# A change to a kernel

A Trainium2 kernel in raw Bass. Each change is traced through the code before it is run; then its result is given, and at the end why.

## The inputs

From the reference program:

~~~python
D_MODEL = 1024
BATCH = 1
SEQ = 512
DEPTH = 2
DEC_BATCH = 1
DEC_SEQ = 32
PAST_LEN = 256
CHUNK = 64
QBLK = 128
RBLK = 16
N_AB = (DEPTH + 1) // 2
N_CD = DEPTH // 2
A_HEADS = 4
A_DK = 128
A_DV = 128
B_HEADS = 4
B_DK = 64
B_DV = 128
B_GATE_RANK = 16
B_GATE_NORM = 16.0
C_HEADS = 8
C_HD = 64
D_HEADS = 8
D_KV_HEADS = 2
D_HD = 64
IDX_HEADS = 4
IDX_DIM = 64
IDX_TOPK_MAX = 256
IDX_SCALE = (IDX_DIM ** -0.5) * (IDX_HEADS ** -0.5)
FFN_HIDDEN = ((8 * D_MODEL // 3 + 255) // 256) * 256
AB_SIZES = (A_HEADS * A_DK, A_HEADS * A_DK, A_HEADS * A_DV, A_HEADS * A_DV,
            B_HEADS * B_DK, B_HEADS * B_DK, B_HEADS * B_DV, B_HEADS * B_DV, B_GATE_RANK)
AB_IN = sum(AB_SIZES)
AB_MIX = A_HEADS * A_DV + B_HEADS * B_DV
CD_SIZES = (C_HEADS * C_HD, C_HEADS * C_HD, C_HEADS * C_HD, C_HEADS,
            D_HEADS * D_HD, D_KV_HEADS * D_HD, D_KV_HEADS * D_HD, IDX_HEADS * IDX_DIM, IDX_DIM, IDX_HEADS)
CD_IN = sum(CD_SIZES)
F32 = jnp.float32
def setup_inputs(seed: int = 0) -> dict:
    key = jax.random.key(seed)
    ks = iter(jax.random.split(key, 32))
    def nrm(shape, scale=1.0, offset=0.0):
        return offset + scale * jax.random.normal(next(ks), shape, dtype=F32)
    return {
        'x_prompt': nrm((BATCH, SEQ, D_MODEL)),
        'x_sample': nrm((DEC_BATCH, DEC_SEQ, D_MODEL)),
        'state_hgrn': nrm((N_AB, DEC_BATCH, A_HEADS, A_DK, A_DV), 0.5),
        'state_gla': nrm((N_AB, DEC_BATCH, B_HEADS, B_DK, B_DV), 1.0),
        'cache_fox_k': nrm((N_CD, DEC_BATCH, PAST_LEN, C_HEADS, C_HD)),
        'cache_fox_v': nrm((N_CD, DEC_BATCH, PAST_LEN, C_HEADS, C_HD)),
        'cache_fox_logf': jax.nn.log_sigmoid(nrm((N_CD, DEC_BATCH, PAST_LEN, C_HEADS), 0.5, 2.0)),
        'cache_dsa_k': nrm((N_CD, DEC_BATCH, PAST_LEN, D_KV_HEADS, D_HD)),
        'cache_dsa_v': nrm((N_CD, DEC_BATCH, PAST_LEN, D_KV_HEADS, D_HD)),
        'cache_dsa_ik': nrm((N_CD, DEC_BATCH, PAST_LEN, IDX_DIM)),
        'norm_mix': nrm((DEPTH, D_MODEL), 0.05, 1.0),
        'norm_ffn': nrm((DEPTH, D_MODEL), 0.05, 1.0),
        'norm_final': nrm((D_MODEL,), 0.05, 1.0),
        'ab_w_in': nrm((N_AB, D_MODEL, AB_IN), D_MODEL ** -0.5),
        'ab_w_out': nrm((N_AB, AB_MIX, D_MODEL), AB_MIX ** -0.5),
        'hgrn_lb_logits': nrm((N_AB + 1, A_HEADS * A_DK), 0.5),
        'hgrn_gnorm': nrm((N_AB, A_DV), 0.05, 1.0),
        'gla_w_gk': nrm((N_AB, B_GATE_RANK, B_HEADS * B_DK), B_GATE_RANK ** -0.5),
        'gla_b_gk': nrm((N_AB, B_HEADS * B_DK), 0.1),
        'gla_gnorm': nrm((N_AB, B_DV), 0.05, 1.0),
        'cd_w_in': nrm((N_CD, D_MODEL, CD_IN), D_MODEL ** -0.5),
        'cd_w_out': nrm((N_CD, CD_MIX, D_MODEL), CD_MIX ** -0.5),
        'fox_f_bias': nrm((N_CD, C_HEADS), 0.1, 2.0),
        'ffn_w_in': nrm((DEPTH, D_MODEL, 2 * FFN_HIDDEN), D_MODEL ** -0.5),
        'ffn_w_out': nrm((DEPTH, FFN_HIDDEN, D_MODEL), FFN_HIDDEN ** -0.5),
    }
def setup_inputs(seed=0):
    import zlib
    import numpy as np
    out = dict(_drawn_inputs(seed))
    spreads = {}
    factors = {}
    for name, (base, spread) in spreads.items():
        noise = np.random.default_rng([zlib.crc32(name.encode()), seed]).standard_normal(out[name].shape)
        drawn = base * np.exp(spread * noise) if base else spread * noise
        out[name] = __import__('jax').numpy.asarray(drawn.astype(out[name].dtype))
    for name, factor in factors.items():
        out[name] = (out[name] * factor).astype(out[name].dtype)
    return out
~~~

## The kernel

This version passes the check below. Parts that the changes do not touch are left out, as marked.

~~~python
from contextlib import ExitStack
import concourse.bass as bass
from concourse import mybir
ALU = mybir.AluOpType
ACT = mybir.ActivationFunctionType
F32 = mybir.dt.float32
F32R = mybir.dt.float32r
BF16 = mybir.dt.bfloat16
U32 = mybir.dt.uint32
AX_X = mybir.AxisListType.X
P = 128
SLOTS = 4
LEAD = 2
class Chain:
    def __init__(self, eng, sem):
        self.eng, self.sem, self.n = eng, sem, 0
    def add(self, ins):
# ... lines 18 to 23 left out
def build(nc, I, O):
    D = I["x_prompt"].shape[2]
    TP = I["x_prompt"].shape[1]
    TS = I["x_sample"].shape[1]
    T = TP + TS
    KT = D // P
    NT = TP // P
    HALF = T // 2
    AH, ADK, ADV = I["state_hgrn"].shape[2:]
    BH, BDK, BDV = I["state_gla"].shape[2:]
    PAST, CH, HD = I["cache_fox_k"].shape[2:]
    DKV = I["cache_dsa_k"].shape[3]
    IDX = I["cache_dsa_ik"].shape[3]
    RANK = I["gla_w_gk"].shape[1]
# ... lines 38 to 40 left out
    BLK = 32
    MID = BLK // 2 - 1
    NB = TP // BLK
# ... lines 44 to 70 left out
    OFG = DKV * HD + 4 * IDX + IDX + 4
    TBW = OFG + CH
# ... lines 73 to 82 left out
    C_LR = len(plan)
# ... lines 84 to 102 left out
    C_BV = len(plan)
# ... lines 104 to 110 left out
        for e, c0 in enumerate([AG + i * P] if kind == "a" else [BG + 2 * i * P, BG + (2 * i + 1) * P]):
# ... lines 112 to 126 left out
    C_M1 = len(plan)
# ... lines 128 to 134 left out
    for t in range(4):
        if t == 2:
            C_CV = len(plan)
# ... lines 138 to 162 left out
    use = [0] * SLOTS
# ... lines 164 to 171 left out
    jof = {key: j for j, key in enumerate(order)}
    for c0 in (0, C_BV, C_M1, C_CV):
        for c in range(c0 + 1, c0 + 4):
            jof[c] = jof[c0]
    with ExitStack() as ctx:
        def sb(name, shape, dt=F32):
            return ctx.enter_context(nc.sbuf_tensor(name, shape, dt))
        sems = {}
        def sem(name):
            if name not in sems:
                sems[name] = ctx.enter_context(nc.semaphore(name))
            return sems[name]
        xT = sb("xT", [P, KT, T])
        xh, xl = sb("x_hi", [P, KT, T], F32R), sb("x_lo", [P, KT, T], F32R)
        o_at = nc.sbuf_base
        oh, ol = sb("o_hi", [P, KT, T], F32R), sb("o_lo", [P, KT, T], F32R)
# ... lines 188 to 196 stand in the diff
        par = sb("par", [P, 52])
        small = sb("small", [P, 112])
        AR = 17408
        arena = sb("arena", [P, AR])
        ps = ctx.enter_context(nc.psum_tensor("ps", [P, 8, 512], F32))
# ... lines 202 to 206 left out
        raw_landed = [sem(f"raw_landed{s}") for s in range(SLOTS)]
        hi_done, lo_done, chunk_done = sem("hi_done"), sem("lo_done"), sem("chunk_done")
        job_done = sem("job_done")
        pair_free = [sem("pair_free0"), sem("pair_free1")]
        dve_s, act_s, pe_s, pool_s = sem("dve_s"), sem("act_s"), sem("pe_s"), sem("pool_s")
        s_par, s_const = sem("s_par"), sem("s_const")
        x_landed = [sem(f"x_landed{i}") for i in range(NT + 1)]
        xc_act, xc_dve, raw_hi, raw_lo = sem("x_copied_act"), sem("x_copied_dve"), sem("raw_x_hi"), sem("raw_x_lo")
# ... lines 215 to 221 stand in the diff
        o_hi, o_lo = sem("o_hi"), sem("o_lo")
        x_turned, y_turned, y_ready, y_scaled = sem("x_turned"), sem("y_turned"), sem("y_ready"), sem("y_scaled")
        s_out = sem("s_out")
        rows, prow = [], {}
        for names, src, n in [(("mix0", "mix1"), I["norm_mix"], 8), (("ffn0", "ffn1"), I["norm_ffn"], 8), (("final",), I["norm_final"], 8),
                              (("lb0", "lb1"), I["hgrn_lb_logits"], 4), (("ga",), I["hgrn_gnorm"], 1), (("gb",), I["gla_gnorm"], 1),
                              (("bgk",), I["gla_b_gk"], 2)]:
            at = sum(r[1] for r in rows)
            for j, name in enumerate(names):
                prow[name] = at + j * n
            src = src.rearrange("l (k p) -> (l k) p", p=P) if len(src.shape) == 2 else src.rearrange("(k p) -> k p", p=P)
            rows.append((src, n * len(names)))
        NPR = sum(r[1] for r in rows)
# ... lines 235 to 238 left out
        NG = rows[0][1]
# ... lines 240 to 243 left out
        par_in = arena[0:NPR - NG, 6000 + P:6000 + 2 * P]
# ... lines 245 to 251 left out
        rcol = sb("rcol", [P, NT + 1])[:, :]
# ... lines 253 to 262 left out
        def wait_done(eng, c, it=0):
            eng.wait_ge(chunk_done, c + 1 + 4 * it)
        def frees(c):
            return pair_free[jof[c] % 2]
        def wait_freed(eng, c, it=0):
# ... lines 268 to 274 left out
        val = area((NT + 1) * D).rearrange("p (i d) -> p i d", i=NT + 1)
# ... lines 276 to 278 left out
        s0h = area(AH * ADV).rearrange("p (h v) -> p h v", h=AH)
        s0g = area(BH // 2 * BDV).rearrange("p (h v) -> p h v", h=BH // 2)
        att = area(2 * T).rearrange("p (r t) -> p r t", r=2)
        gate = area(2 * T).rearrange("p (r t) -> p r t", r=2)
        ktm = area((NT + 1) * P).rearrange("p (i k) -> p i k", i=NT + 1)
        rst = area((NB + 1) * ADV).rearrange("p (n v) -> p n v", n=NB + 1)
# ... lines 285 to 290 stand in the diff
        smask = m0_only[:, BH * BDK + P:BH * BDK + P + T // 2].bitcast(BF16)
        cm = small[:, 1:25]
# ... lines 293 to 295 left out
        tx = sb("tx", [P, 2, 2])
        s_m0in, s_m0c, gk_done, u_act, u_dve = (sem(n) for n in ("m0_in", "m0_const", "gk_done", "unit_act", "unit_dve"))
        s_val, s_lb, gate_sig, q_decayed, state_final, att_parts = (sem(n) for n in (
            "val_done", "lb_done", "gate_sig", "q_decayed", "state_final", "att_parts"))
        r_kt, r_ktm, r_att, r_attm, r_w, r_r, r_intra, r_o, r_ors, r_tm, r_ot, m0_out = (sem(n) for n in (
# ... lines 301 to 353 left out
        SW = TBW - DKV * HD
        stage = x_area[:, PAST + 3 * T:PAST + 3 * T + (NT + 1) * SW].rearrange("p (i n) -> p i n", i=NT + 1)
        at = PAST + 3 * T + (NT + 1) * SW
# ... lines 357 to 364 left out
        fb = small[:, 49:49 + CH]
        s_m1in, s_m1c, c_turned, c_out, m1_out = (sem(n) for n in ("m1_in", "m1_const", "cache_turned", "cache_taken", "m1_out"))
        tb_out, i_turned, i_out, lf_biased, lf_abs, lf_ready, lf_turned, lf_out, cp_done = (sem(n) for n in (
            "tb_taken", "idx_turned", "idx_taken", "lf_biased", "lf_abs", "lf_ready", "lf_turned", "lf_taken", "cp_done"))
        sc_done, sc_relu, sc_acc, cv_out, k_turned, k_taken = (sem(n) for n in (
            "score_done", "score_relu", "score_added", "cv_taken", "k_turned", "k_taken"))
        at_m, at_l, at_mx, at_e, at_r, at_p, at_t, at_v, at_h, at_o = (sem(n) for n in (
            "att_masks", "att_logits", "att_max", "att_exp", "att_rec", "att_probs", "att_turned", "att_values",
            "att_hi", "att_lo"))
# ... lines 374 to 380 stand in the diff
        groups, pairs_end = [], []
        for d, t in OUT:
            groups += [(w, None) for w in range(2)] if t is None else pair_groups(t)
            pairs_end.append(len(groups) - 1)
        NX, NS = len(groups) // 2, len(groups) // 4
        ring = [2 * (jof[C_CQ[1]] % 2), 2 * (jof[C_CQ[1]] % 2) + 1, 4, 5, 2 * (jof[C_CV] % 2), 2 * (jof[C_CV] % 2) + 1]
# ... lines 387 to 395 left out
        hi_at = {2 * j: FILL[j] + SLOTS for j in range(len(FILL))}
        for j in range(4):
            hi_at[[s for s in range(2 * NS) if 4 * j + 3 in pieces(s, 0) + pieces(s, 1)][0]] = C_O1D + j
        assert len(hi_at) == 11 and [hi_at[s] for s in sorted(hi_at)] == list(range(FILL[0] + SLOTS, C_F[1]))
        fill_done, fill_free, o1_done, mb_ready = sem("fill_done"), sem("fill_free"), sem("o1_done"), sem("mb_ready")
# ... lines 401 to 403 left out
        @block.sync
        def _(sp):
# ... lines 406 to 411 stand in the diff
                    v = raw[parts, c % SLOTS, 0:shape[0] * shape[1]].rearrange("p (k n) -> p k n", k=shape[0])
                    v = v[:, sub, :] if isinstance(sub, slice) else v[:, sub[0], sub[1]]
                    sp.dma_start(v, src if at is None else at).then_inc(raw_landed[c % SLOTS], 16)
            def ffn_part(l, cb, itp, r0, n):
                with sp.Fori(0, n // 2) as i:
                    for k in range(4):
                        load(cb + k, itp + i, w_f1[l][:, :, bass.ds((i * 2 + k // 2 + r0) * P + (k % 2) * FH, P)])
                with sp.Fori(0, 2) as i:
# ... lines 420 to 449 left out
            for i in range(NT + 1):
# ... lines 451 to 454 left out
                dst = O["y_prompt"][0, i * P:(i + 1) * P, :] if i < NT else O["y_sample"][0]
# ... lines 456 to 460 left out
        def _(pool):
# ... lines 462 to 482 left out
            def low_rank_weights():
                pool.wait_ge(hi_done, C_LR + 1)
                ch.link(pool.memset(wg[:, :, RANK:BLK], 0.0))
                scale = par[:, prow["mix0"]:prow["mix0"] + KT].rearrange("p (k o) -> p k o", o=1).broadcast_to([P, KT, RANK])
# ... lines 487 to 491 left out
            def halves_lo(c):
                pool.wait_ge(hi_done, c + 1)
                pool.tensor_tensor(wl[:, c, 0:512], raw[:, c, 0:512], wh[:, c, 0:512].bitcast(F32), ALU.subtract)
                pool.tensor_tensor(wl[:, c, 512:], raw[:, c, 512:], wh[:, c, 512:].bitcast(F32), ALU.subtract).then_inc(lo_done, 1)
# ... lines 496 to 501 left out
            ch.add(pool.memset(smask[:, :], 1.0))
            ch.link(pool.memset(matt[:, :], 1.0))
            pool.memset(smask[:, 0:T:BLK], 0.0).then_inc(s_m0c, 1)
            ch.link(pool.affine_select(out=matt[:, :], in_=matt[:, :], compare_op=ALU.is_ge, fill=0.0, base=0,
                                       pattern=[[1, P]], channel_multiplier=-1))
# ... lines 507 to 514 stand in the diff
            ch.add(pool.memset(cp[0:96, :], 0.0))
            ch.add(pool.memset(sel[0:96], 0.0))
            ch.add(pool.memset(caus, 0.0))
            ch.add(pool.memset(ident4, 0.0))
# ... lines 519 to 543 left out
        def _(act):
# ... lines 545 to 556 left out
            def first_x():
# ... lines 558 to 569 left out
                def square(k):
                    if k >= 3:
                        act.wait_ge(s_acc, k - 2)
                    act.activation(acc if k == 0 else sq2[:, k % 2, :], xT[:, k, :], ACT.Square).then_inc(s_sq, 1)
                hi(0)
                x_copy(1)
                act.wait_ge(s_part, 2)
                act.wait_ge(xc_dve, 2)
# ... lines 578 to 580 left out
                for q in range(1, SLOTS):
                    hi(q)
                    x_copy(2 * q + 1)
                    x_hi(2 * q)
                    x_hi(2 * q + 1)
                    square(2 * q)
# ... lines 587 to 596 stand in the diff
                        ahead(C_BV + 1)
                    act.wait_ge(s_nt, k + 1)
                    act.activation(xh[:, k, :], ntmp[:, k % NR, :], ACT.Copy).then_inc(s_nh, 1)
            def rms(n, b=6):
                act.wait_ge(s_ss, n + 1)
                act.wait_ge(s_const, 3)
                if n == 4:
                    for m, i0, i1 in token_tiles:
                        ins = act.activation(rcol[0:m, i0:i1], ps[0:m, b, HALF + i0:HALF + i1], ACT.Sqrt, bias=eps_c[0:m], scale=1.0 / D)
# ... lines 606 to 628 left out
            def ffn_part(l, cb, itp, hx, n, last=False):
                with act.Fori(0, n // 2) as i:
                    it = itp + i
# ... lines 632 to 672 left out
            def decays(u):
                kind, a0, d0 = units[u][0], UA[u], UD[u]
                scale = 1.0 if kind == "a" else 1.0 / 16.0
# ... lines 676 to 701 left out
            def states(u):
                kind, i, hs, s0 = unit(u)
                act.wait_ge(state_final, 2 * (u + 1))
                for ko, kz, vc, hd in hs:
                    for out, n in (("p_", NB - 1), ("s_", NB)):
                        dst = O[out + "hgrn"][0, 0, hd] if kind == "a" else O[out + "gla"][0, 0, hd - AH]
                        act.dma_start(dst, rst[ko:ko + kz, n, :]).then_inc(m0_out, 16)
            def head_out(u, e):
# ... lines 710 to 718 left out
                for m, i0, i1 in token_tiles:
                    r = rss[e][0:m, i0:i1]
                    ins = act.activation(r, r, ACT.Sqrt, bias=eps_c[0:m], scale=1.0 / ADV)
                ins.then_inc(r_ors, 1)
            def head_hi(u, e):
# ... lines 724 to 754 stand in the diff
            ahead(C_BV)
# ... lines 756 to 766 stand in the diff
                    head_hi(u - 1, last(u - 1))
                if u + 1 < NU:
# ... lines 769 to 774 left out
                else:
                    out_gate(u, 0)
                    ahead(C_O0 + SLOTS - 1 - LEAD)
# ... lines 778 to 802 left out
            def out_tm(name, src):
                for pre, s, n in (("p_", src[:, 0:NT], TP), ("s_", src[0:TS, NT], TS)):
                    dst = O[pre + name][0, 0]
                    if len(dst.shape) == 3:
                        dst = dst.rearrange("t h n -> t (h n)")
                    if n == TP:
                        dst = dst.rearrange("(i p) n -> p i n", p=P)
                    act.dma_start(dst, s).then_inc(m1_out, 16)
            def attention():
# ... lines 812 to 866 left out
                for s in range(2 * NS + 1):
# ... lines 868 to 878 left out
                    if s == 0:
                        act.wait_ge(cv_out, NT)
                        wait_freed(act, C_CV)
                        out_tm("fox_v", cv)
                    elif s == KEYS_AT[NT]:
                        act.wait_ge(k_taken, NT + 1)
                        out_tm("fox_k", k_out)
# ... lines 886 to 901 stand in the diff
                act.activation(stage[0:m, i, :], ps[0:m, b, P:TBW], ACT.Copy, scale=rcol[0:m, i:i + 1]).then_inc(tb_out if i < NT else frees(C_M1), 1)
            ahead(C_CK[0])
            act.wait_ge(lf_biased, 2)
            for n, (m, i0, i1) in enumerate(token_tiles):
                a_ = lf_a[0:m, i0:i1]
                ch.link(act.activation(a_, lf_z[0:m, i0:i1], ACT.Abs))
                ch.link(act.activation(a_, a_, ACT.Exp, scale=-1.0))
# ... lines 909 to 914 left out
            for r, parts in enumerate([[(0, 0, P, iqT[:, 0]), (1, 0, P, iqT[:, 1])], [(0, 0, IDX, ikT), (1, IDX, P, ikT)]]):
                act.wait_ge(i_turned, r + 1)
                if r == 1:
                    act.wait_ge(lf_turned, 1)
                    for n0, b, o, m in ((0, 4, 2 * P, 2 * P), (2 * P, 6, 2 * P, 2 * P), (TP + PAST, 5, 2 * P + TS, TS)):
                        act.activation(lf[:, n0:n0 + m], ps[0:CH, b, o:o + m], ACT.Copy).then_inc(lf_out, 1)
                for n, p0, p1, dst in parts:
                    for b, n0, n1 in split:
                        act.activation(dst[p0:p1, n0:n1], ps[p0:p1, 4 + 2 * n + b, 0:n1 - n0], ACT.Copy).then_inc(i_out, 1)
# ... lines 924 to 932 left out
            take(C_CQ[1], qT[:, 1], 1.0 / 8.0)
            for c in range(C_CV, C_CV + 4):
# ... lines 935 to 945 stand in the diff
            attention()
            act.wait_ge(m1_out, 16 * 12)
# ... lines 948 to 961 left out
        def _(pe):
            PASSES = ((wh, 0), (wh, 1), (wl, 0))
            def wait_pair(j, jx=0):
                if j >= 2 or not isinstance(jx, int):
                    pe.wait_ge(pair_free[j % 2], j // 2 + jx)
# ... lines 967 to 987 left out
            def turn_in(q):
                pe.wait_ge(x_landed[q], 16)
                for k in (2 * q, 2 * q + 1):
                    if q > 0:
                        pe.wait_ge(*((xc_act, q) if k % 2 else (xc_dve, 1 if q == 1 else q + 1)))
                    for i in range(NT):
                        mm = pe.transpose(ps[:, k % 2, i * P:(i + 1) * P], x_in[:, i, k * P:(k + 1) * P], ident[:, :])
# ... lines 995 to 997 left out
            pe.transpose(ps[:, 2, 0:NG], gam_in, ident[0:NG, 0:NG]).then_inc(s_part, 1)
            turn_in(0)
            pe.wait_ge(x_landed[NT], 16)
            for k in range(KT):
                mm = pe.transpose(ps[:, 3, k * TS:(k + 1) * TS], xs_in[:, k * P:(k + 1) * P], ident[0:TS, 0:TS])
            mm.then_inc(x_turned, 1)
            keep_busy(2)
            def turn_params():
                n = NPR - NG
                pe.wait_ge(s_par, 16 * (len(rows) - 1))
                pe.transpose(ps[:, 3, 2 * P + NG:2 * P + NPR], par_in, ident[0:n, 0:n]).then_inc(s_part, 1)
            def low_rank():
                pe.wait_ge(lo_done, C_LR + 1)
                wait_pair(jof[C_LR])
                for k0 in (0, 4):
                    for h in range(2):
                        for g in range(4):
# ... lines 1015 to 1025 stand in the diff
                    for kk in range(2):
                        k = 2 * q + kk
                        for a in range(3):
                            if a == 0:
                                pe.wait_ge(raw_hi if k else raw_hi0, max(k, 1))
                            elif a == 1:
# ... lines 1032 to 1061 stand in the diff
                if n < 4:
                    for h in range(2):
                        mm = pe.matmul(ps[:, b + h, 0:HALF], ones[:, :], acc[:, h * HALF:(h + 1) * HALF], start=True, stop=True)
                if n in (0, 2, 4):
                    for i in range(NT + 1):
                        m = P if i < NT else TS
                        mm = pe.matmul(ps[0:m, b, HALF + i:HALF + i + 1], acc[:, i * P:i * P + m], ones[:, 0:1],
                                       start=True, stop=True)
                mm.then_inc(s_ss, 1)
            def xready(n):
                return lambda k: pe.wait_ge(s_nl, KT * n + k + 1)
            def turn_caches():
                pe.wait_ge(s_const, 2)
# ... lines 1075 to 1121 left out
            def first_rows(n):
# ... lines 1123 to 1134 left out
                mm.then_inc(chunk_done if n % 4 == 3 else fill_done, 1)
            def last_rows(m, ks, begin=True, end=True):
                c, e, b = C_O1D + m // 2, m % 2, 2 * (jof["o1", m] % 2)
                if begin:
                    pe.wait_ge(lo_done, c + 1)
                    wait_pair(jof["o1", m])
                for k in ks:
                    for a, (w, x) in enumerate(PASSES):
                        for h in range(2):
                            mm = pe.matmul(ps[:, b + h, 0:HALF], w[:, c % SLOTS, k * 2 * P + e * P:k * 2 * P + (e + 1) * P],
                                           (oh, ol)[x][:, 4 + k, h * HALF:(h + 1) * HALF],
                                           start=(begin and k == ks[0] and a == 0), stop=(end and k == ks[-1] and a == 2))
                if end:
                    mm.then_inc(chunk_done if e else o1_done, 1)
# ... lines 1149 to 1182 stand in the diff
                    if c0 == C_CV and k == 0:
                        pe.wait_ge(sc_relu, 12 + i + 1)
                    for a, (w, x) in enumerate(PASSES):
# ... lines 1186 to 1209 stand in the diff
                pe.wait_ge(lo_done, c0 + q + 1)
# ... lines 1211 to 1224 stand in the diff
                    j = jof["gk", u]
                    wait_pair(j)
                    wait_freed(pe, C_LR)
# ... lines 1228 to 1231 left out
                job(c_key[u], X0 if u else (oh, ol), ready=xready(0) if u else None)
            def at(b, n0, n1):
# ... lines 1234 to 1365 left out
            def attention():
# ... lines 1367 to 1404 left out
                def logits(s):
# ... lines 1406 to 1411 left out
                    if tiles is None:
                        for x in pair_x:
                            L = lbank(x)
                            for k, t, e, _, kc_, _, o, qs, ks in heads_of(x):
                                pe.matmul(L[o:o + 32, 0:PAST], qs, kc_, start=False, stop=True, skip_group_check=True,
                                          tile_position=(e * HD, o))
                                mm = pe.matmul(L[o:o + 32, PAST:KS], qs, ks, start=False, stop=True,
                                               skip_group_check=True, tile_position=(e * HD, o))
# ... lines 1420 to 1436 left out
                def values(s):
# ... lines 1438 to 1447 left out
                    if tiles is None:
                        for x in (x0, x0 + 1):
                            w = groups[x][0]
                            for t in ([2 * w] if s >= NS else [2 * w, 2 * w + 1]):
                                n, at = (4 * TS, 0) if s >= NS else (2 * TS, t % 2 * 2 * TS)
# ... lines 1453 to 1575 left out
        def _(dve):
            ch = Chain(dve, dve_s)
            def add_square(n, m):
# ... lines 1579 to 1581 left out
                dve.tensor_tensor(acc, acc, sq2[:, m % 2, :], ALU.add).then_inc(s_acc, 1)
            def first_copy(k):
                dve.wait_ge(x_turned, k + 2 if k else 1)
                dve.tensor_copy(xT[:, k, 0:TP], ps[:, 0, :]).then_inc(xc_dve, 1)
            def first_lo(k):
# ... lines 1587 to 1592 stand in the diff
            dve.wait_ge(s_part, 2)
            dve.wait_ge(xc_dve, 1)
            dve.tensor_scalar(oh[:, 0, 0:TP], xT[:, 0, 0:TP], pc("mix0", 0), None, ALU.mult).then_inc(raw_hi0, 1)
            dve.wait_ge(x_turned, 3)
            dve.tensor_copy(xT[:, :, TP:T], ps[:, 3, 0:KT * TS].rearrange("p (k t) -> p k t", k=KT)).then_inc(xc_dve, 1)
            dve.wait_ge(xc_dve, 2)
            dve.tensor_scalar(oh[:, 0, TP:T], xT[:, 0, TP:T], pc("mix0", 0), None, ALU.mult).then_inc(raw_hi0, 1)
            first_lo(0)
            first_lo(1)
            first_copy(2)
            dve.wait_ge(s_part, 3)
            dve.tensor_copy(par[:, NG:NPR], ps[:, 3, 2 * P + NG:2 * P + NPR]).then_inc(s_part, 1)
            first_lo(2)
            first_lo(3)
            add_square(0, 1)
            for q in (2, 3):
                first_copy(2 * q)
                add_square(0, 2 * q - 2)
# ... lines 1611 to 1615 left out
            def first_norm():
                def lo_part(k):
                    dve.wait_ge(s_nh, k + 1)
                    dve.tensor_tensor(xl[:, k, :], ntmp[:, k % NR, :], xh[:, k, :].bitcast(F32), ALU.subtract).then_inc(s_nl, 1)
                for k in range(KT):
                    if k >= NR:
                        dve.wait_ge(s_nl, k - NR + 1)
                    dve.scalar_tensor_tensor(out=ntmp[:, k % NR, :], in0=xT[:, k, :], scalar=pc("mix0", k), in1=rstd[:, :],
                                             op0=ALU.mult, op1=ALU.mult).then_inc(s_nt, 1)
# ... lines 1625 to 1627 left out
            def add_back(n, c0):
# ... lines 1629 to 1635 left out
                for m in range(KT):
# ... lines 1637 to 1643 left out
                    dve.tensor_tensor(two(xT[:, m, :]), pair(key), two(xT[:, m, :]), ALU.add).then_inc(frees(key), 1)
                    if n == 4:
                        wait_freed(dve, c0 + m)
                        dve.tensor_scalar(x_out[:, m, :], xT[:, m, :], pc("final", m), None, ALU.mult).then_inc(x_scaled, 1)
                        rest(m)
                    elif m > 0:
# ... lines 1650 to 1655 stand in the diff
                    dve.tensor_copy(ckc[:, t:t + 2, :], ps[:, 4 + t // 2, :].rearrange("p (t k) -> p t k", t=2)).then_inc(c_out, 1)
                dve.wait_ge(c_turned, 2)
                dve.tensor_copy(dkc, ps[:, 6, 0:PAST]).then_inc(c_out, 1)
                dve.tensor_copy(ikc, ps[:, 6, PAST:2 * PAST]).then_inc(c_out, 1)
                dve.tensor_copy(lf[:, TP:TP + PAST], ps[0:CH, 7, 0:PAST]).then_inc(c_out, 1)
            def ffn_part(l, cb, itp, hx, n, last=False):
                with dve.Fori(0, n // 2) as i:
                    it = itp + i
                    for k in range(2):
# ... lines 1665 to 1668 left out
                        wait_done(dve, g, it)
# ... lines 1670 to 1807 left out
            def head_gate(u, e):
# ... lines 1809 to 1813 left out
                for b, n0, n1 in split:
                    ins = dve.scalar_tensor_tensor(out=osb[:, n0:n1], in0=ps[:, b0 + b, 0:n1 - n0], scalar=gn, in1=gate[:, e, n0:n1],
# ... lines 1816 to 1928 left out
            def take_half(n):
# ... lines 1930 to 1936 left out
                for n0, n1 in rest + [main]:
                    c0 = h * HALF + n0
                    if c == C_DK:
                        out = dk_s if (n0, n1) in rest else kT[:, 0, c0:c0 + n1 - n0]
                        ins = dve.tensor_tensor(out, ps[:, 7, n0:n1], rstd[:, c0:c0 + n1 - n0], ALU.mult)
                    else:
                        t = C_CQ.index(c) if c in C_CQ else C_DQ.index(c)
                        out = dq_s[:, t, :] if (n0, n1) in rest else qT[:, t, c0:c0 + n1 - n0]
                        ins = dve.scalar_tensor_tensor(out=out, in0=ps[:, 7, n0:n1], scalar=1.0 / 8.0, in1=rstd[:, c0:c0 + n1 - n0],
# ... lines 1946 to 1955 left out
            def attention():
# ... lines 1957 to 1980 left out
                def outputs(x):
# ... lines 1982 to 1988 left out
                    for e in range(2):
                        r = slice(e * HD, (e + 1) * HD)
                        bv = b[r, 0:2 * P].rearrange("p (t e n) -> p t e n", t=4, e=2)[:, :, e, :]
                        ins = dve.tensor_tensor(ol[r, 4 * dsa:4 * dsa + 4, TP:T], bv, oh[r, 4 * dsa:4 * dsa + 4, TP:T].bitcast(F32), ALU.subtract)
# ... lines 1993 to 2073 left out
def kernel(**inputs):
# ... lines 2075 to 2078 left out
    arrays, I, O = {}, {}, {}
    for name in _INS:
        a = np.ascontiguousarray(inputs[name])
        arrays[f"in_{name}"] = a
        I[name] = nc.dram_tensor(f"in_{name}", a.shape, mybir.dt.from_np(a.dtype), kind="ExternalInput").ap()
    xp, xs = inputs["x_prompt"].shape, inputs["x_sample"].shape
# ... lines 2085 to 2090 left out
    for name in _OUTS:
        O[name] = nc.dram_tensor(f"out_{name}", tuple(shapes[name]), F32, kind="ExternalOutput").ap()
# ... lines 2093 to 2095 left out
~~~

## The check

Each version is built for the chip and then run in the instruction-level simulator with its race detector on. The run must end, and the outputs must be finite and agree with the reference within bounds. A version can fail by a data race, a semaphore race, a deadlock, NaN or inf, wrong values, a read of memory that it has not written, or a refusal by the build. The simulator fills memory that was never written with NaN and refuses most reads of bytes that still belong to an earlier tile. The race detector takes semaphore waits and drains, with what follows from them, as order. Queue order serves between TensorE's matmuls and transposes, except in the row-tile case below; on another engine it does not order a compute instruction's write after an earlier compute instruction's read, whatever the distance. It also counts as data races, when nothing orders them, two engines on one PSUM bank and 32-partition quadrant, reads included; two matmuls from different row tiles of one tiling mode into one bank and quadrant; and two Pool instructions in which different Q7 cores both read or both write the same 16 partitions, the cores being counted from each operand's start partition. A wait on an engine's compute instruction covers its earlier compute instructions. Most reads of SBUF or PSUM bytes last written under another tensor's name are refused, padding included.

## Change 1, to the kernel above

~~~diff
--- before.py
+++ after.py
@@ -188,9 +188,9 @@
         raw = sb("w_raw", [P, SLOTS, EW])
         wh, wl = sb("w_hi", [P, SLOTS, EW], F32R), sb("w_lo", [P, SLOTS, EW], F32R)
         idx2 = nc.alloc_sbuf_tensor_at("idx2", [P, TP], F32, offset=o_at + 4 * 4 * T)
-        rest_sb = oh[0:TS, 0, 0:512]
-        rows2 = ol[:, KT - 1, 0:KT * 2 * TS].rearrange("p (k t) -> p k t", k=KT)
-        ident_r = sb("ident_r", [TS, TS], F32R)
+        xs_m1 = nc.alloc_sbuf_tensor_at("xs_m1", [P, KT, TS], F32, offset=o_at + 4 * (2 * KT - 1) * T)
+        parts_m1 = nc.alloc_sbuf_tensor_at("parts_m1", [P, 512], F32, offset=o_at + 4 * (2 * KT - 2) * T)
+        fold = sb("fold", [P, TS])
         ident = sb("ident", [P, P])
         identb = sb("identb", [P, P], BF16)
         ones = sb("ones", [P, P])
@@ -215,7 +215,7 @@
         raw_hi0, s_gam, lr_done, s_wgk = sem("raw_x_hi0"), sem("gamma_in"), sem("low_rank_done"), sem("wgk_zeroed")
         s_part = sem("s_part")
         tile_done = sem("tile_done")
-        rest_copied, rest_added, rows_paired = sem("rest_copied"), sem("rest_added"), sem("rows_paired")
+        parts_copied, parts_added, xs_gained, s_fold = sem("parts_copied"), sem("parts_added"), sem("sample_gained"), sem("fold_made")
         s_sq, s_ss, s_rs, s_nt, s_nh, s_nl = (sem(n) for n in ("sq_done", "ss_done", "rstd_done", "norm_done", "norm_hi", "norm_lo"))
         f_sig, f_mul, f_hi, f_lo = sem("f_sig"), sem("f_mul"), sem("f_hi"), sem("f_lo")
         s_acc, s_rt, x_scaled, k_scaled = sem("squares_added"), sem("rcol_done"), sem("x_scaled"), sem("k_scaled")
@@ -285,6 +285,8 @@
         t1, t2, t3, t4 = (area(T) for _ in range(4))
         osb, osq = area(T), area(T)
         lrT = gate[:, 1, :]
+        xs_m0 = att[:, 0, 0:KT * TS].rearrange("p (k t) -> p k t", k=KT)
+        parts_m0 = att[:, 1, 0:512]
         m0_only = sb("m0_only", [P, BH * BDK + P + T // 2])[:, :]
         wgk = m0_only[:, 0:BH * BDK]
         matt = m0_only[:, BH * BDK:BH * BDK + P]
@@ -374,7 +376,8 @@
         at_c = [sem("att_copied0"), sem("att_copied1")]
         N_M0_OUT = sum(2 * (1 if kind == "a" else 2) for kind, _ in units)
         TM = [0, C_BV, C_M1, C_CV]
-        SECTIONS = [C_M1, C_CV]
+        PART_LOADS = {c0 + q: c0 + (q | 1) for c0 in TM for q in range(4)}
+        gain = lambda name: par[:, prow[name]:prow[name] + KT].rearrange("p (k o) -> p k o", o=1).broadcast_to([P, KT, TS])
         def pair_groups(t):
             return [(2 * t + e, tiles) for tiles in ([(0, 0, P), (1, P, 2 * P)], [(2, 0, 3 * P)], [(3, 0, 4 * P)]) for e in range(2)]
         OUT = [(0, 0), (0, 1), (0, 2), (0, 3), (0, None), (1, 0), (1, 1), (1, 2), (1, None), (1, 3)]
@@ -406,6 +409,8 @@
             def load(c, it=0, at=None):
                 if c >= SLOTS or not isinstance(it, int):
                     sp.wait_ge(lo_done, c - SLOTS + 1 + 4 * it)
+                if isinstance(it, int) and c - SLOTS in PART_LOADS:
+                    sp.wait_ge(chunk_done, PART_LOADS[c - SLOTS] + 1)
                 if isinstance(it, int) and c == C_LR + SLOTS:
                     sp.wait_ge(lr_done, 1)
                 for parts, shape, sub, src in plan[c]:
@@ -507,8 +512,13 @@
             mv = matt[:, :].rearrange("p (b l) -> p b l", l=BLK)
             pool.affine_select(out=mv, in_=mv, compare_op=ALU.is_ge, fill=0.0, base=0,
                                pattern=[[-BLK, P // BLK], [0, BLK]], channel_multiplier=1).then_inc(s_m0c, 1)
-            for c in range(C_LR):
-                halves_lo(c)
+            halves_lo(0)
+            halves_lo(1)
+            pool.wait_ge(xc_dve, 2)
+            pool.wait_ge(s_part, 2)
+            pool.tensor_tensor(xs_m0, xT[:, :, TP:T], gain("mix0"), ALU.mult).then_inc(xs_gained, 1)
+            halves_lo(2)
+            halves_lo(3)
             low_rank_weights()
             los(C_LR + 1, C_F[0] + PART)
             pool.wait_ge(m0_out, 16 * N_M0_OUT)
@@ -587,10 +597,6 @@
                     square(2 * q + 1)
                 for c in range(SLOTS, SLOTS + LEAD):
                     hi(c)
-            def pair_rows(n):
-                act.wait_ge(s_nl, KT * (n + 1))
-                for x, at in ((xh, 0), (xl, TS)):
-                    act.activation(rows2[:, :, at:at + TS], x[:, :, TP:T], ACT.Copy).then_inc(rows_paired, 1)
             def first_norm():
                 for k in range(KT):
                     if k == 4:
@@ -724,31 +730,29 @@
                 h = heads_before[u] + e
                 wait_freed(act, ("turn", u, e))
                 act.activation(oh[:, unit(u)[2][e][3], :], osb, ACT.Copy).then_inc(o_hi, 1)
-            def copy_rest(c0, N):
-                act.activation(rest_sb[:, 0:N], ps[TS:2 * TS, 2 * (jof[c0] % 2), 0:N], ACT.Copy).then_inc(rest_copied, 1)
-            def wait_rest(c0):
-                act.wait_ge(rest_added, SECTIONS.index(c0) + 1)
+            def copy_parts(c0, dst, N):
+                act.wait_ge(tile_done, NT * TM.index(c0) + 1)
+                act.activation(dst[:, 0:N], ps[:, 2 * (jof[c0] % 2), 0:N], ACT.Copy).then_inc(parts_copied, 1)
+            def sample_bank(c0):
+                return 2 * (jof[c0] % 2) + 1
             def wait_tile(c0, i):
                 if i == NT - 1:
                     wait_done(act, c0 + 3)
                 else:
                     act.wait_ge(tile_done, NT * TM.index(c0) + i + 2)
-            def take_rest(c0, N):
-                act.wait_ge(tile_done, NT * TM.index(c0) + 1)
-                copy_rest(c0, N)
-            def take_values(c0, v0, rows):
+            def take_values(c0, v0):
                 for i in range(NT):
                     wait_tile(c0, i)
-                    act.activation(val[:, i, v0:v0 + 512], ps[:, 4 + i, :], ACT.Copy, scale=rows[:, i:i + 1]).then_inc(s_val, 1)
-            def take_sample_values(c0, v0):
-                act.wait_ge(tile_done, NT * TM.index(c0) + 1)
-                act.activation(val[0:TS, NT, v0:v0 + 512], ps[0:TS, 2 * (jof[c0] % 2), :], ACT.Copy, scale=rcol[0:TS, NT:NT + 1])\
-                   .then_inc(frees(c0), 1)
+                    act.activation(val[:, i, v0:v0 + 512], ps[:, 4 + i, :], ACT.Copy, scale=rcol[:, i:i + 1]).then_inc(s_val, 1)
+                    if i == 1:
+                        act.wait_ge(parts_added, TM.index(c0) + 1)
+                        act.activation(val[0:TS, NT, v0:v0 + 512], ps[0:TS, sample_bank(c0), :], ACT.Copy, scale=rcol[0:TS, NT:NT + 1])\
+                           .then_inc(frees(c0), 1)
             first_x()
+            copy_parts(0, parts_m0, 512)
             rms(0, 0)
-            take_sample_values(0, 0)
             ahead(C_LR)
-            take_values(0, 0, rcol)
+            take_values(0, 0)
             key_gates(0)
             query_gate(0)
             decays(0)
@@ -756,11 +760,9 @@
             first_norm()
             act.wait_ge(s_lb, 2)
             act.activation(cm[:, 4:12], cm[:, 4:12], ACT.Exp).then_inc(s_lb, 1)
-            act.wait_ge(s_const, 3)
-            act.activation(ident_r[:, :], ident[0:TS, 0:TS], ACT.Copy).then_inc(rest_copied, 1)
             ahead(C_BV + 3 - LEAD + 1)
-            take_sample_values(C_BV, AH * ADV)
-            take_values(C_BV, AH * ADV, rcol)
+            copy_parts(C_BV, parts_m0, 512)
+            take_values(C_BV, AH * ADV)
             for u in range(NU):
                 turned_keys(u)
                 if u > 0:
@@ -886,16 +888,15 @@
                     elif s == KEYS_AT[NT + 2]:
                         act.wait_ge(k_taken, NT + 3)
                         out_tm("dsa_k", k_out[:, :, 0:P])
-            pair_rows(2)
             hp[0] = C_M1 + LEAD
             for c in range(C_M1, C_M1 + 4):
                 ahead(c)
             rms(2, 2 * (jof["norm"] % 2))
-            take_rest(C_M1, TBW)
-            for i in range(NT + 1):
-                m, b = (P, 4 + i) if i < NT else (TS, 2 * (jof[C_M1] % 2))
+            copy_parts(C_M1, parts_m1, TBW)
+            for i in [0, 1, NT, 2, 3]:
+                m, b = (P, 4 + i) if i < NT else (TS, sample_bank(C_M1))
                 if i == NT:
-                    wait_rest(C_M1)
+                    act.wait_ge(parts_added, TM.index(C_M1) + 1)
                 else:
                     wait_tile(C_M1, i)
                 act.activation(dv[0:m, i, :], ps[0:m, b, 0:P], ACT.Copy, scale=rcol[0:m, i:i + 1])
@@ -935,11 +936,11 @@
                 ahead(c)
             act.wait_ge(sc_acc, 16)
             act.activation(small[:, 111:112], eps_c, ACT.Exp)
-            take_rest(C_CV, CH * HD)
-            for i in range(NT + 1):
-                m, b = (P, 4 + i) if i < NT else (TS, 2 * (jof[C_CV] % 2))
+            copy_parts(C_CV, parts_m1, CH * HD)
+            for i in [0, 1, NT, 2, 3]:
+                m, b = (P, 4 + i) if i < NT else (TS, sample_bank(C_CV))
                 if i == NT:
-                    wait_rest(C_CV)
+                    act.wait_ge(parts_added, TM.index(C_CV) + 1)
                 else:
                     wait_tile(C_CV, i)
                 act.activation(cv[0:m, i, :], ps[0:m, b, :], ACT.Copy, scale=rcol[0:m, i:i + 1]).then_inc(cv_out if i < NT else frees(C_CV), 1)
@@ -1015,11 +1016,24 @@
                             mm = pe.matmul(ps[BLK * g:BLK * (g + 1), bank(C_LR) + h, 0:HALF], wg[:, k0 + g, :],
                                            xT[:, k0 + g, h * HALF:(h + 1) * HALF], start=(k0 == 0), stop=(k0 == 4), skip_group_check=True)
                 mm.then_inc(lr_done, 1)
+            def sample_parts(c0, q, N):
+                xs = xs_m0 if c0 < C_M1 else xs_m1
+                for g in range(4):
+                    k = 2 * (q - 1) + g
+                    mm = pe.matmul(ps[BLK * g:BLK * (g + 1), 2 * (jof[c0] % 2), 0:N], xs[:, k, :],
+                                   raw[:, (c0 + k // 2) % SLOTS, (k % 2) * N:(k % 2 + 1) * N], start=(q == 1), stop=(q == KT // 2 - 1),
+                                   skip_group_check=True)
+                return mm
+            def sample_sum(c0, N):
+                n = TM.index(c0) + 1
+                pe.wait_ge(parts_copied, n)
+                pe.wait_ge(s_fold, 1)
+                pe.matmul(ps[0:TS, 2 * (jof[c0] % 2) + 1, 0:N], fold[:, :], (parts_m0 if c0 < C_M1 else parts_m1)[:, 0:N],
+                          start=True, stop=True).then_inc(parts_added, 1)
             def first_section():
                 def product(q, kk, a, i):
                     k, (w, x) = 2 * q + kk, PASSES[a]
-                    out = ps[:, 4 + i, :] if i < NT else ps[0:TS, 2 * (jof[0] % 2), :]
-                    return pe.matmul(out, (oh, ol)[x][:, k, i * P:min(T, (i + 1) * P)], w[:, q, kk * 512:(kk + 1) * 512],
+                    return pe.matmul(ps[:, 4 + i, :], (oh, ol)[x][:, k, i * P:(i + 1) * P], w[:, q, kk * 512:(kk + 1) * 512],
                                      start=(k == 0 and a == 0), stop=(k == KT - 1 and a == 2))
                 for q in range(KT // 2 - 1):
                     pe.wait_ge(hi_done, q + 1)
@@ -1032,30 +1046,33 @@
                                 pe.wait_ge(raw_lo, k + 1)
                             elif kk == 0:
                                 pe.wait_ge(lo_done, q + 1)
-                            for i in range(NT + 1):
-                                if k == 0 and a == 0 and i == NT:
-                                    pe.wait_ge(raw_hi0, 2)
+                            for i in range(NT):
                                 mm = product(q, kk, a, i)
                             if a == 0 and k < 3:
                                 turn_in(k + 1)
                                 if k == 0:
                                     turn_params()
-                        if k == 5:
-                            pe.wait_ge(xc_dve, 5)
-                            pe.wait_ge(xc_act, 4)
-                            norm(0, 0)
+                    if q == 1:
+                        pe.wait_ge(xs_gained, 1)
+                        mm = sample_parts(0, q, 512)
                     mm.then_inc(chunk_done, 1)
                 q = KT // 2 - 1
+                pe.wait_ge(hi_done, q + 1)
+                sample_parts(0, q, 512).then_inc(tile_done, 1)
+                pe.wait_ge(xc_dve, 5)
+                pe.wait_ge(xc_act, 4)
+                norm(0, 0)
                 pe.wait_ge(raw_lo, KT)
                 pe.wait_ge(lo_done, q + 1)
-                for i in [NT] + list(range(NT)):
+                for i in range(NT):
                     for kk in range(2):
                         for a in range(3):
                             mm = product(q, kk, a, i)
-                    if i != NT - 1:
+                    if i < NT - 1:
                         mm.then_inc(tile_done, 1)
-                    if i == NT:
+                    if i == 0:
                         low_rank()
+                        sample_sum(0, 512)
                 mm.then_inc(chunk_done, 2)
             def norm(n, b=6):
                 pe.wait_ge(s_acc, (KT - 1) * (n + 1))
@@ -1149,34 +1166,31 @@
             def out_projection(c0, ready, m0=0):
                 for m in range(m0, KT):
                     job(c0 + m, (oh, ol), ready=ready)
-            def add_rest(c0, N):
-                pe.wait_ge(rest_copied, SECTIONS.index(c0) + 2)
-                pe.matmul(ps[0:TS, 2 * (jof[c0] % 2), 0:N], ident_r[:, :], rest_sb[:, 0:N], start=False, stop=True,
-                          skip_group_check=True).then_inc(rest_added, 1)
             def second_section():
                 def product(q, kk, i):
                     k, s = 2 * q + kk, (C_BV + q) % SLOTS
-                    out = ps[:, 4 + i, :] if i < NT else ps[0:TS, 2 * (jof[C_BV] % 2), :]
                     for a, (w, x) in enumerate(PASSES):
-                        mm = pe.matmul(out, (oh, ol)[x][:, k, i * P:min(T, (i + 1) * P)], w[:, s, kk * 512:(kk + 1) * 512],
+                        mm = pe.matmul(ps[:, 4 + i, :], (oh, ol)[x][:, k, i * P:(i + 1) * P], w[:, s, kk * 512:(kk + 1) * 512],
                                        start=(k == 0 and a == 0), stop=(k == KT - 1 and a == 2))
                     return mm
                 for q in range(KT // 2 - 1):
                     pe.wait_ge(lo_done, C_BV + q + 1)
                     for kk in range(2):
                         for i in range(NT):
-                            product(q, kk, i)
-                    if q == 0:
+                            mm = product(q, kk, i)
+                    if q == 1:
                         wait_pair(jof[C_BV])
-                    for kk in range(2):
-                        mm = product(q, kk, NT)
+                        mm = sample_parts(C_BV, q, 512)
                     mm.then_inc(chunk_done, 1)
                 q = KT // 2 - 1
                 pe.wait_ge(lo_done, C_BV + q + 1)
-                for i in [NT] + list(range(NT)):
+                sample_parts(C_BV, q, 512).then_inc(tile_done, 1)
+                for i in range(NT):
                     for kk in range(2):
                         mm = product(q, kk, i)
                     mm.then_inc(tile_done if i != NT - 1 else chunk_done, 1)
+                    if i == 0:
+                        sample_sum(C_BV, 512)
             def tm_section(c0, N, ready=None, between=None):
                 def tile(q, kk, i):
                     k, s = 2 * q + kk, (c0 + q) % SLOTS
@@ -1186,24 +1200,18 @@
                         mm = pe.matmul(ps[:, 4 + i, 0:N], (xh, xl)[x][:, k, i * P:(i + 1) * P], w[:, s, kk * N:(kk + 1) * N],
                                        start=(k == 0 and a == 0), stop=(k == KT - 1 and a == 2))
                     return mm
-                def sample_rows(q):
-                    s = (c0 + q) % SLOTS
-                    if q == 0:
-                        wait_pair(jof[c0])
-                        pe.wait_ge(rows_paired, 2)
-                    for kk in range(2):
-                        for w in (wh, wl):
-                            mm = pe.matmul(ps[0:2 * TS, 2 * (jof[c0] % 2), 0:N], rows2[:, 2 * q + kk, :], w[:, s, kk * N:(kk + 1) * N],
-                                           start=(q + kk == 0 and w is wh), stop=(2 * q + kk == KT - 1 and w is wl))
-                    return mm
                 for q in range(KT // 2 - 1):
                     pe.wait_ge(lo_done, c0 + q + 1)
                     for kk in range(2):
                         if ready is not None:
                             ready(2 * q + kk)
                         for i in range(NT):
-                            tile(q, kk, i)
-                    sample_rows(q).then_inc(chunk_done, 1)
+                            mm = tile(q, kk, i)
+                    if q == 1:
+                        wait_pair(jof[c0])
+                        pe.wait_ge(xs_gained, 2)
+                        mm = sample_parts(c0, q, N)
+                    mm.then_inc(chunk_done, 1)
                     if q == 0 and between is not None:
                         between()
                 q = KT // 2 - 1
@@ -1211,14 +1219,13 @@
                 if ready is not None:
                     ready(KT - 2)
                     ready(KT - 1)
-                sample_rows(q).then_inc(tile_done, 1)
+                sample_parts(c0, q, N).then_inc(tile_done, 1)
                 for i in range(NT):
                     for kk in range(2):
                         mm = tile(q, kk, i)
-                    if i < NT - 1:
-                        mm.then_inc(tile_done, 1)
-                mm.then_inc(chunk_done, 1)
-                add_rest(c0, N)
+                    mm.then_inc(tile_done if i < NT - 1 else chunk_done, 1)
+                    if i == 0:
+                        sample_sum(c0, N)
             def key_jobs(u):
                 kind, i, hs, s0 = unit(u)
                 if kind == "b":
@@ -1587,6 +1594,8 @@
                 dve.wait_ge(raw_hi if k else raw_hi0, k or 2)
                 dve.scalar_tensor_tensor(out=ol[:, k, :], in0=xT[:, k, :], scalar=pc("mix0", k), in1=oh[:, k, :].bitcast(F32),
                                          op0=ALU.mult, op1=ALU.subtract).then_inc(raw_lo, 1)
+            dve.wait_ge(s_const, 2)
+            dve.tensor_reduce(fold[:, :], ident[:, :].rearrange("p (g t) -> p t g", g=4), AX_X, ALU.add).then_inc(s_fold, 1)
             dve.wait_ge(s_part, 1)
             dve.tensor_copy(par[:, 0:NG], ps[:, 2, 0:NG]).then_inc(s_part, 1)
             first_copy(0)
@@ -1650,6 +1659,8 @@
                         rest(m - 1)
                 if n < 4:
                     rest(KT - 1)
+                if n == 2:
+                    dve.tensor_tensor(xs_m1[:, :, :], xT[:, :, TP:T], gain("mix1"), ALU.mult).then_inc(xs_gained, 1)
             def take_caches():
                 dve.wait_ge(c_turned, 1)
                 for t in range(0, 4, 2):
~~~

### Trace

1. Hunks in order.
- Allocations: `rest_sb`, `rows2` and `ident_r` go. `xs_m1` and `parts_m1` are placed over the bytes of `ol[:, 7]` and `ol[:, 6]`; `fold` [P, 32] is new.
- Semaphores: three go, and `parts_copied`, `parts_added`, `xs_gained`, `s_fold` come.
- `xs_m0` and `parts_m0` are views of `att` in the arena.
- `PART_LOADS` and `gain` are new; `load` gets a `chunk_done` wait.
- Pool writes `xs_m0` between `halves_lo(1)` and `halves_lo(2)`.
- ACT loses `pair_rows` and the `ident_r` copy, gains `copy_parts`, and evacuates in the order 0, 1, NT, 2, 3.
- PE: `sample_parts` runs at q=1 and q=3 into the even bank of a pair, `sample_sum` into the odd bank; `norm(0, 0)` moves later.
- DVE: the `fold` reduce comes first, and `xs_m1` is written in `add_back(2)`.

2. Arithmetic of `sample_parts`. `k = 2 * (q - 1) + g`: q=1 gives k=0..3, q=3 gives 4..7. Slot `(c0 + k // 2) % SLOTS` gives chunks c0, c0+1, then c0+2, c0+3. Column group `(k % 2) * N` matches the `kk * N` that `wh` uses. Group g writes partitions 32g to 32g+31, summing k=g and k=g+4. `start` at q=1 clears only its own quadrant, as the Trainium skill's PSUM page describes. All operands are fp32 with K=128 and M=32, so these are column tiles of one full row tile and no row tiles clash. N is 512 or TBW = 128+256+64+4+8 = 460, so one bank is enough.

3. `fold`. `ident` is regrouped p (g t) -> p t g and summed over g, so fold[p, t] = 1 where p % 32 == t. `fold.T @ parts` therefore adds the four quadrants. The result is rows 0..31 of x·gain·W, still scaled by `rcol`. The old operands (`oh`/`ol`, `xh`/`xl`) were used unnormalised too, with the same `rcol` scale after them. PE waits `s_fold` 1. Which `s_const` value covers `ident` is set in left-out lines; DVE takes 2, as `turn_caches` does.

4. Does `xs_m0` see written data? Pool waits `xc_dve` 2 (the sample copy into `xT`) and `s_part` 2 (the gamma copy). `turn_params` raises `s_part` only after PE has met `raw_hi0`, which DVE raises after its own wait for 2, so the value 2 cannot come from PE early. PE waits `xs_gained` 1. These waits need only the transposes ahead of the products, so Pool does not block the section.

5. Banks in the first section. Old code already accumulated there while `turn_in` used banks 0 and 1 and `norm(0, 0)` wrote them, so `jof[0]` is odd: parts go to bank 2 and the sum to bank 3. Bank 2 held the gammas; DVE's read is behind `s_part` 2, hence behind `xs_gained`. Bank 3 held the sample transposes and the parameters; DVE copies both before `first_lo(2)`, and PE waits `raw_lo` 8 before the sum. `norm` now waits `xc_dve` 5 and `xc_act` 4 after the q=3 `sample_parts`. The removed `raw_hi0` 2 wait guarded `oh[:, 0, TP:T]`; the `raw_lo` waits cover that write before the key jobs.

6. Raw slots. PE now reads `raw`, so could a load overwrite it? Loads of c0+4 and c0+5 wait `chunk_done` c0+2, raised by the last product of `sample_parts` at q=1. Loads of c0+6 and c0+7 wait c0+4, at section end. PE matmuls complete in order, so the reads are over. On the reading side, `hi_done` or `lo_done` follows the landing.

7. Does the later load close a cycle? First section: `hi(4)` and `hi(5)` need `chunk_done` 2, which needs only earlier ACT work. Then `copy_parts(0)` waits `tile_done` 1, raised after `hi_done` 4. Then comes `rms(0, 0)`, then `ahead(C_LR)` with `hi(6)`, whose load needs `chunk_done` 4. PE raises it from 3 to 5 at the end. Before that it needs `parts_copied` 1, `lo_done` of C_LR and the pair that `rms` frees, all ahead of `hi(6)` on ACT. No cycle.

8. The other sections. C_BV: `ahead(C_BV + 2)` brings chunk C_BV+4, needing q=1 done. PE at q=1 waits `wait_pair`, which the old code also met before its first `chunk_done`. C_M1: the `ahead` loop reaches C_M1+5, so PE must pass q=1 before ACT reaches `rms(2)`. The needs include `s_nl`, `xs_gained` 2 and the pair two jobs earlier; the "norm" job, if adjacent, has the other parity. `xs_gained` comes from DVE after `add_back(2)`. C_CV: the loop body is only `ahead(c)`, and no relu sits between it and `act.wait_ge(sc_acc, 16)`, so the `sc_relu` values come earlier or from another engine. No cycle is visible.

9. Counts. Each section adds 1 + 3 to `tile_done`: parts at 4n+1, tile i at 4n+i+2, the last tile through `chunk_done`. `copy_parts` and `wait_tile` agree. In `take_values` at i=1, `parts_added` n+1 needs only the `sample_sum` after tile 0. `parts_copied` n is met first, since `copy_parts` precedes the tiles on ACT.

10. Buffer reuse. `parts_m0` is rewritten for C_BV after `tile_done` 5, later in PE order than the first `sample_sum`; `parts_m1` for C_CV likewise. Does `att` hold anything else then? Summing the arena: 5120+512+256+1088+1088+640+2176+2176+1088 = 14144 of 17408, and the left-out lines 276 to 278 stand before `att`. Where `acc`, `sq2` and `ntmp` lie is left out, so their separation from `att` is not shown.

11. `xs_m1` and `parts_m1` are written and read under their own names. `xs_m1` takes 256 of 544 columns and `parts_m1` 512, so they do not meet. `idx2` lies in the `oh` half. PE's earlier reads of `ol`, or of a hidden block there, end before the last `add_back(2)` job that DVE waited for. Attention rewrites `ol` after PE has moved beyond the C_CV sum.

12. The DVE read of `xT` in `xs_m1` follows DVE's own write for m=7. The Trainium skill's VectorE page warns that program order does not make that safe. `rest(KT - 1)` stands between, and its body is left out. It must raise `s_nl`; `first_lo` and `lo_part` show the pattern of waiting for ACT's hi part, which itself follows the add. With such a wait the order exists, though the line is not printed.

13. Evacuation order. `stage` and `cv` tiles 2 and 3 now come after the NT row that frees the pair. A consumer waiting only on that free would read early; the printed one, `out_tm("fox_v", cv)`, waits `cv_out` NT and the free. `val` row NT now precedes the third `s_val` instead of the first. Its readers are left out.

14. Weighing. Counts, banks, slots and load order close. The riskiest new access is PE's read of `raw`, closed by `sp.wait_ge(chunk_done, PART_LOADS[c - SLOTS] + 1)`. What remains is in unseen lines: `rest`, the arena neighbours and consumers of the reordered rows; a failure there would be a data race. The forecast is that the version passes.

Verdict before the run: it passes the check (chance of passing: 72 in 100).

### Result

The version failed with a data race.

~~~text
PsumBankConflict: PSUM bank conflict (core 0): PE WRITE(ps) and the earlier DVE READ(ps) both use PSUM bank 3, partitions 0-31, and nothing orders them: the earlier instruction is DVE instruction #5 and engine PE is only synchronized with DVE instructions through #4.
Prior Instruction I-10604 : DVE TensorCopy wait:S[x_turned]>=3 out=[dt.float32@xT_set+512:[[4352, 128], [544, 8], [1, 32]]] in=[dt.float32@ps_set+1536:[[4096, 128], [1, 256]]]  update:S[x_copied_dve]++1
Current Instruction I-2621 :  PE Matmult wait:S[s_par]>=96 out=[dt.float32@ps_set+1808:[[4096, 128], [1, 36]]] in=[dt.float32@ident_set:[[128, 36], [1, 36]], dt.float32@arena_set+6128:[[17408, 36], [1, 128]]] start_tensor_calc=True stop_tensor_calc=True is_transpose=True tile_size=(64, 128) tile_position=(0, 0)  update:S[s_part]++1
~~~

## Trying a fix

The current instruction is the transpose in `turn_params`: its offset 1808 is bank 3, column 272, that is `2 * P + NG`. The prior one, DVE #5, copies the sample columns from bank 3 into `xT[:, :, TP:T]` and raises `x_copied_dve` to 2. PE reaches `turn_params` with `raw_hi0` at 1 and `xc_dve` at 1 from `turn_in(1)`; the former covers DVE #4 only. Before the change, the first sample product waited for `raw_hi0` 2, raised after the sample copy. The change removed that wait with the product. A repair must order PE after the copy before it writes bank 3 again. `turn_params` is the first such writer, so the wait belongs there. Bank 3's next printed writer, `sample_sum`, follows `raw_lo` 8; bank 2's writer follows `xs_gained`.

~~~diff
--- before.py
+++ after.py
@@ -1007,4 +1007,5 @@
                 n = NPR - NG
                 pe.wait_ge(s_par, 16 * (len(rows) - 1))
+                pe.wait_ge(raw_hi0, 2)
                 pe.transpose(ps[:, 3, 2 * P + NG:2 * P + NPR], par_in, ident[0:n, 0:n]).then_inc(s_part, 1)
             def low_rank():
~~~

The second `raw_hi0` increment follows DVE's wait for `xc_dve` 2, so PE writes bank 3 only after the sample copy. DVE needs just the gamma and first token transposes for it, all ahead on PE, so no cycle arises, and no count changes. What may still show is a fault hidden so far: the arena neighbours of `xs_m0`, the wait inside `rest` before `xs_m1`, or a reader of the reordered evacuations. Those rest on left-out lines. Chance of passing: 72 in 100.

The patched version failed with a data race.

~~~text
RaceCondition: Single-core race (core 0)
WRITE(arena) without proper synchronization with prior op READ(arena) which is PE instruction #325, but this WRITE is only synchronized with PE instructions through #276.
Prior Instruction I-2953 :  PE Matmult wait:S[pair_free0]>=3 out=[dt.float32@ps_set:[[4096, 32], [1, 512]]] in=[dt.float32@w_raw_set+3072:[[4096, 128], [1, 512]], dt.float32@arena_set+9152:[[17408, 128], [1, 32]]] start_tensor_calc=True stop_tensor_calc=False tile_size=(128, 32) tile_position=(0, 0) 
Current Instruction I-10724 : DVE Memset wait:S[chunk_done]>=4 out=[dt.float32@arena_set+9152:[[17408, 128], [1, 1088]]] mode=Const constant=0  update:S[dve_s]++1
~~~

### A second try, on top of the first

The first fault is gone; another that it hid now shows. PE #325 reads 32 columns from arena 9152, `xs_m0`, into bank 0: with its `pair_free0` wait, that is the q=1 `sample_parts` of C_BV. DVE's memset clears all 1088 columns of `att` from 9152 after `chunk_done` 4, ordered only through PE #276. The change laid `xs_m0` and `parts_m0` on `att` for both sections, but unit 0 likely claims `att` once the first ends. A wait would move that claim; C_BV needs other storage. `osb` is free: it holds head outputs, likely needing keys that ACT turns after `take_values(C_BV, AH * ADV)`. ACT can rebuild the gained columns there after the norm, and lay the parts over them once `tile_done` 5 shows them read. Both halves of the slip move.

~~~diff
--- before.py
+++ after.py
@@ -288,4 +288,6 @@
         xs_m0 = att[:, 0, 0:KT * TS].rearrange("p (k t) -> p k t", k=KT)
         parts_m0 = att[:, 1, 0:512]
+        xs_bv = osb[:, 0:KT * TS].rearrange("p (k t) -> p k t", k=KT)
+        parts_bv = osb[:, 0:512]
         m0_only = sb("m0_only", [P, BH * BDK + P + T // 2])[:, :]
         wgk = m0_only[:, 0:BH * BDK]
@@ -761,6 +763,12 @@
             act.wait_ge(s_lb, 2)
             act.activation(cm[:, 4:12], cm[:, 4:12], ACT.Exp).then_inc(s_lb, 1)
+            act.wait_ge(s_nl, KT)
+            wait_done(act, C_BV - 1)
+            for k in range(KT):
+                g0 = prow["mix0"] + k
+                ins = act.activation(xs_bv[:, k, :], xT[:, k, TP:T], ACT.Copy, scale=par[:, g0:g0 + 1])
+            ins.then_inc(xs_gained, 1)
             ahead(C_BV + 3 - LEAD + 1)
-            copy_parts(C_BV, parts_m0, 512)
+            copy_parts(C_BV, parts_bv, 512)
             take_values(C_BV, AH * ADV)
             for u in range(NU):
@@ -1019,5 +1027,5 @@
                 mm.then_inc(lr_done, 1)
             def sample_parts(c0, q, N):
-                xs = xs_m0 if c0 < C_M1 else xs_m1
+                xs = xs_m0 if c0 == 0 else xs_bv if c0 == C_BV else xs_m1
                 for g in range(4):
                     k = 2 * (q - 1) + g
@@ -1030,5 +1038,6 @@
                 pe.wait_ge(parts_copied, n)
                 pe.wait_ge(s_fold, 1)
-                pe.matmul(ps[0:TS, 2 * (jof[c0] % 2) + 1, 0:N], fold[:, :], (parts_m0 if c0 < C_M1 else parts_m1)[:, 0:N],
+                parts = parts_m0 if c0 == 0 else parts_bv if c0 == C_BV else parts_m1
+                pe.matmul(ps[0:TS, 2 * (jof[c0] % 2) + 1, 0:N], fold[:, :], parts[:, 0:N],
                           start=True, stop=True).then_inc(parts_added, 1)
             def first_section():
@@ -1182,4 +1191,5 @@
                     if q == 1:
                         wait_pair(jof[C_BV])
+                        pe.wait_ge(xs_gained, 2)
                         mm = sample_parts(C_BV, q, 512)
                     mm.then_inc(chunk_done, 1)
@@ -1211,5 +1221,5 @@
                     if q == 1:
                         wait_pair(jof[c0])
-                        pe.wait_ge(xs_gained, 2)
+                        pe.wait_ge(xs_gained, 3)
                         mm = sample_parts(c0, q, N)
                     mm.then_inc(chunk_done, 1)
~~~

C_BV no longer touches `att`, so the memset meets only reads of the first section. `xs_gained` now counts Pool, ACT, DVE in that order, and PE waits for 1, 2 and 3. ACT's new waits need only work ahead of C_BV, and it already holds the hi chunks PE needs for q=1, so no cycle is visible. The risks are an unseen tenant of `osb`, an early reader of a reordered row, and the `rest` wait before `xs_m1`. Chance of passing: 60 in 100.

The patched version passed the check.

The run confirms both moves together; the `osb` patch was not run alone, and the version was not run on a chip. It cures both conflicts. It gives up one Pool product serving both sections: ACT gains the columns again behind two waits. That `osb` is free was a guess at left-out lines. The first try's "just the gamma and first token transposes" is false: `dve.wait_ge(x_turned, 3)` also needs the sample transposes.

## Why change 1 failed

The removed `i == NT` trip at k=0, a=0 had executed `pe.wait_ge(raw_hi0, 2)`, which ordered PE after the sample copy before `turn_params`. The rule is stated by the check and by the Trainium skill's PSUM page: disjoint columns do not help inside one bank and quadrant. On a chip, an overlap raises `PSUM_COLLISION` and the read mostly returns wrong data. Whether the two overlap in time there is not run.

The second fault is one of storage. A view laid on another buffer is safe only while the bytes under it are unclaimed. `xs_m0` is written once, early, and read again in C_BV, while `att` is claimed between the sections. Ordering the second read after the memset would not save the value, since it would read zeros; the other order would hold the claim back until the reads of C_BV end. Before the change the products of both sections read `oh` and `ol`, not `att`.

The trace in hindsight. Step 5 went wrong. It closed bank 3 with "DVE copies both before `first_lo(2)`, and PE waits `raw_lo` 8 before the sum", which orders only the new `sample_sum`. It then said the removed wait "guarded `oh[:, 0, TP:T]`", assuming that a wait protects only the operand beside it.

Step 4 had the first `raw_hi0` increment rightly after `s_part` 2, but did not ask whether `xc_dve` 2 also came before it.

The sums in step 10 recount correctly, and it asked whether `att` holds anything else by then. It answered with the neighbours `acc`, `sq2` and `ntmp`, not with the use of `att` itself. `xs_m0` is written once and read in both sections, so the question covered the whole span between them. The memset that claims `att` there stands in a left-out line, so the second fault could be suspected but not shown.

Step 14 repeated the first error with "Counts, banks, slots and load order close". Its claim that what remains is in unseen lines is false for the first fault, whose deciding lines are printed. It listed the arena neighbours and named a data race as the likely failure, yet it did not name either fault.

To carry over. When a change deletes a matmul together with its wait, list every later PE access that the wait also ordered, and find for each what still orders it after the other engine's conflicting access; for a PSUM write that is any access, read or write, to the same bank and quadrant, even at disjoint columns. When it lays a value over another buffer, check that buffer's owner up to the value's last read.
